# A change to a kernel

A Trainium2 kernel in Tile. Each change is traced through the code before it is run; then its result is given, and at the end why.

## The inputs

From the reference program:

~~~python
D_MODEL = 2048
BATCH = 1
SEQ = 256
DEPTH = 2
DEC_BATCH = 8
DEC_SEQ = 4
PAST_LEN = 2048
PAGE_SIZE = 128
S5_WIDTH = D_MODEL // 2
CONV_WIDTH = D_MODEL - S5_WIDTH
S5_GROUP_CH = 16
S5_GROUPS = S5_WIDTH // S5_GROUP_CH
S5_STATE = 64
IN_COLS = S5_WIDTH + 2 * CONV_WIDTH
CONV_K = 31
D_FF = (11 * D_MODEL) // 4
FFN_K = 3
PE_DIM = 256
LN_EPS = 1e-5
DT_MIN = 1e-3
DT_MAX = 1e-1
ALPHA = (2.0 * DEPTH) ** 0.25
BETA = (8.0 * DEPTH) ** -0.25
kernel_name = "hymba_s5_conformer_convffn_deepnorm_step"
~~~

The reference program's inputs, by name, type and shape:

~~~text
x_prompt: float32 [1, 256, 2048]
x_sample: float32 [8, 4, 2048]
state_s5_re: float32 [2, 8, 64, 64]
state_s5_im: float32 [2, 8, 64, 64]
cache_conv: float32 [2, 8, 30, 1024]
cache_ffn_conv: float32 [2, 8, 2, 11264]
p_prompt: float32 [2, 1, 256, 256]
p_sample: float32 [2, 8, 4, 256]
w_in: float32 [2, 2048, 3072]
s5_lam_re: float32 [2, 64, 64]
s5_lam_im: float32 [2, 64, 64]
s5_log_dt: float32 [2, 64]
s5_b_re: float32 [2, 64, 64, 16]
s5_b_im: float32 [2, 64, 64, 16]
s5_c_re: float32 [2, 64, 16, 64]
s5_c_im: float32 [2, 64, 16, 64]
s5_d: float32 [2, 64, 16]
s5_w_glu: float32 [2, 1024, 1024]
conv_w: float32 [2, 31, 1024]
conv_b: float32 [2, 1024]
conv_ln_g: float32 [2, 1024]
conv_ln_b: float32 [2, 1024]
w_out: float32 [2, 2048, 2048]
ln1_g: float32 [2, 2048]
ln1_b: float32 [2, 2048]
ffn_w_up: float32 [2, 2048, 11264]
ffn_conv_w: float32 [2, 3, 11264]
ffn_conv_b: float32 [2, 11264]
ffn_w_down: float32 [2, 5632, 2048]
ln2_g: float32 [2, 2048]
ln2_b: float32 [2, 2048]
pe_w: float32 [2, 256, 2048]
pe_w_gate: float32 [2, 2048, 2048]
ln3_g: float32 [2, 2048]
ln3_b: float32 [2, 2048]
~~~

## The kernel

This version passes the check below.

~~~python
from contextlib import ExitStack
import concourse.bass as bass
import concourse.tile as tile
from concourse import mybir
from concourse.masks import make_identity
F32 = mybir.dt.float32
F32R = mybir.dt.float32r
I32 = mybir.dt.int32
AF = mybir.ActivationFunctionType
OP = mybir.AluOpType
P = 128
DM = 2048
KD = DM // P
SEQ = 256
NB = 8
NT = 4
TOK = SEQ + NB * NT
DEPTH = 2
GROUPS = 64
ST = 64
CIN = 16
NPAIR = GROUPS // 2
S5C = 8
CVC = 8
CK = 31
FF = 44
FH = (15, 15, 14)
PEK = 2
EPS = 1e-5
ALPHA = (2.0 * DEPTH) ** 0.25
CW = 30 + SEQ + 1
CS = CK - 1 + NT + 1
CBW = CW + NB * CS
STW = CBW - 3
EW = 2 + SEQ + NB * 6
TG = TOK // 3
UB = 8
SB = 8
SPLIT_AHEAD = 2
RAW_BUFS = 4
SUB_BUFS = 5
LO_BUFS = 4
S5_RATE = 2800.0
LOOK = 1
PRM = {}
_o = 0
for _n, _w in (("ln1_g", 16), ("ln1_b", 16), ("ln2_g", 16), ("ln2_b", 16),
               ("conv_b", 8), ("conv_ln_g", 8), ("conv_ln_b", 8), ("s5_d", 8),
               ("ffn_conv_w0", 88), ("ffn_conv_w1", 88), ("ffn_conv_w2", 88), ("ffn_conv_b", 88)):
    PRM[_n] = _o
    _o += _w
NPRM = _o
EPARTS = ((0, 1, 2), (3, 4, 5), (6, 7), (8, 9, 10), (11, 12, 13), (14, 15))
def _order(mat, ms, ks, g):
    ms, ks = list(ms), list(ks)
    out = [(mat, k, m) for k in ks for m in ms[:g]]
    for m in ms[g:]:
        out += [(mat, k, m) for k in ks]
    return out
def layer_phases():
    ph = [("u0", _order("w_in", range(4), range(KD), 4))]
    for j in range(CVC):
        ph.append((f"p{j}", _order("w_in", [8 + j, 16 + j], range(KD), 0)))
        if j == 4:
            ph.append(("u1", _order("w_in", [4, 5], range(KD), 0)))
    ph.append(("u2", _order("w_in", [6], range(KD), 0)))
    ph.append(("u3", _order("w_in", [7], range(KD), 0)))
    ph.append(("oc", _order("w_out", range(KD), range(8, 16), 4)))
    ph.append(("g", _order("s5_w_glu", range(8), range(8), 4)))
    ph.append(("os", _order("w_out", range(KD), range(8), 4)))
    for z, ms in enumerate(EPARTS[:3]):
        ph.append((f"e{z}", _order("pe_w", ms, range(PEK), 0)))
    j0 = 0
    for h, n in enumerate(FH):
        ms = [m for j in range(j0, j0 + n) for m in (j, FF + j)]
        ph.append((f"up{h}", _order("ffn_w_up", ms, range(KD), 4 if h == 0 else 0)))
        ks = list(range(j0, j0 + n))
        dn = [("ffn_w_down", k, m) for m in (0, 1) for k in ks[:-2]]
        dn += [("ffn_w_down", k, m) for m in (0, 1) for k in ks[-2:]]
        dn += _order("ffn_w_down", range(2, KD), ks, 0)
        ph.append((f"dn{h}", dn))
        j0 += n
    for z, ms in enumerate(EPARTS[3:]):
        ph.append((f"e{3 + z}", _order("pe_w", ms, range(PEK), 0)))
    ph.append(("pg", _order("pe_w_gate", range(KD), range(KD), 4)))
    return ph
PHASES = layer_phases()
NBLK = sum(len(b) for _, b in PHASES)
NUNIT = NBLK // UB
assert NUNIT * UB == NBLK
class Core:
    def __init__(self, tc, a, ctx):
        self.tc, self.nc, self.a, self.ctx = tc, tc.nc, a, ctx
        self.bg = []
        self.lz, self.lz_n = None, 0
        self.pos = 0
        self.next_dma = 0
        self.next_hi = 0
        self.next_lo = 0
        self.raw = {}
        self.sub = {}
        self.nblk = DEPTH * NBLK
    def stream_dma(self, upto):
        upto = min(upto, self.nblk // UB - 1)
        while self.next_dma <= upto:
            u = self.next_dma
            t = self.wp.tile([P, UB * P], F32, tag="wraw", name="wraw", bufs=RAW_BUFS)
            self.nc.sync.dma_start(t, self.a["wts"][u])
            self.raw[u] = t
            self.next_dma += 1
    def stream_hi(self, upto):
        upto = min(upto, self.nblk // SB - 1)
        while self.next_hi <= upto:
            s = self.next_hi
            self.stream_dma(s + 1)
            hi = self.wp.tile([P, SB * P], F32R, tag="whi", name="whi", bufs=SUB_BUFS)
            self.nc.scalar.activation(hi, self.raw[s], AF.Copy)
            self.sub[s] = [hi]
            self.next_hi += 1
    def stream_lo(self, upto):
        upto = min(upto, self.nblk // SB - 1)
        while self.next_lo <= upto:
            s = self.next_lo
            self.stream_hi(s)
            lo = self.wp.tile([P, SB * P], F32R, tag="wlo", name="wlo", bufs=LO_BUFS)
            self.nc.vector.tensor_tensor(lo, self.raw.pop(s), self.sub[s][0].bitcast(F32), OP.subtract)
            self.sub[s].append(lo)
            self.next_lo += 1
            self.stream_dma(s + RAW_BUFS)
    def next_block(self):
        s, o = divmod(self.pos, SB)
        if o == 0:
            self.stream_hi(s + SPLIT_AHEAD + 1)
            self.stream_lo(s + SPLIT_AHEAD)
            self.sub.pop(s - 1, None)
            self.tick()
        hi, lo = self.sub[s]
        self.pos += 1
        return hi[:, o * P:(o + 1) * P], lo[:, o * P:(o + 1) * P]
    def start(self, gen, rate):
        b = [gen, rate, 0.0]
        self.bg.append(b)
        return b
    def tick(self):
        for b in list(self.bg):
            b[2] = min(b[2] + b[1], 2 * b[1])
            while b[2] > 0 and self.step(b):
                pass
    def step(self, b):
        try:
            cost = next(b[0])
        except StopIteration:
            if b in self.bg:
                self.bg.remove(b)
            return False
        if cost is None:
            return False
        b[2] -= cost
        return True
    def finish(self, b):
        while b in self.bg:
            self.step(b)
    def pipeline(self, n, stages):
        last = max(d for d, _ in stages)
        for t in range(n + last):
            for d, f in stages:
                if 0 <= t - d < n:
                    f(t - d)
            if t >= last:
                yield
    def lazy(self, gen):
        self.lz, self.lz_n = gen, 0
    def need(self, k):
        while self.lz is not None and self.lz_n <= k + LOOK:
            try:
                next(self.lz)
                self.lz_n += 1
            except StopIteration:
                self.lz = None
    def acc_tile(self):
        return self.ps.tile([P, 512], F32, tag="acc", name="acc", bufs=5)
    def run(self, blocks, xs, evac):
        nc = self.nc
        tot, seen, accs = {}, {}, {}
        for _, k, m in blocks:
            tot[m] = tot.get(m, 0) + 1
            seen[m] = 0
        for _, k, m in blocks:
            hi, lo = self.next_block()
            if m not in accs:
                accs[m] = self.acc_tile()
            out = accs[m][:, :TOK]
            xh, xl = xs(k)
            n = seen[m]
            nc.tensor.matmul(out, hi, xh, start=(n == 0), stop=False)
            nc.tensor.matmul(out, hi, xl, start=False, stop=False)
            nc.tensor.matmul(out, lo, xh, start=False, stop=(n == tot[m] - 1))
            seen[m] += 1
            if seen[m] == tot[m]:
                evac(m, accs.pop(m)[:, :TOK])
    def ln_begin(self, n):
        return {"n": n, "i": 0}
    def ln_tile(self, tag, bufs=1):
        return self.lp.tile([P, TOK], F32, tag=tag, name=tag, bufs=bufs)
    def ln_banks(self, st, n):
        if st["n"] != DM:
            return [self.acc_tile() for _ in range(n)]
        t = self.ps.tile([P, 2, 512], F32, tag="two", name="lnp", bufs=1)
        return [t[:, i] for i in range(n)]
    def ln_acc(self, st, v):
        nc = self.nc
        i = st["i"]
        if i == 0:
            cps = self.ln_banks(st, 1)[0]
            nc.tensor.matmul(cps[:, :TOK], self.ones_1, v, start=True, stop=True)
            st["c"], st["s1"], st["s2"] = self.ln_tile("ln_c"), self.ln_tile("ln_s1"), self.ln_tile("ln_s2")
            nc.scalar.activation(st["c"], cps[:, :TOK], AF.Copy, scale=1.0 / P)
        nc.vector.tensor_tensor(v, v, st["c"], OP.subtract)
        if i == 0:
            nc.scalar.activation(st["s2"], v, AF.Square)
            st["v0"] = v
        else:
            q = self.ln_tile("ln_q", 2)
            nc.scalar.activation(q, v, AF.Square)
            nc.vector.tensor_tensor(st["s1"], st["v0"] if i == 1 else st["s1"], v, OP.add)
            nc.vector.tensor_tensor(st["s2"], st["s2"], q, OP.add)
        st["i"] += 1
    def ln_finish(self, st, fill=None, keep=False):
        nc = self.nc
        fill = fill or (lambda i: None)
        fill(0)
        V = nc.vector
        full, col = (self.ones_d, self.ones_d[:, 0:1]) if st["n"] == DM else (self.ones_v, self.ones_v[:, 0:1])
        b0, b1 = self.ln_banks(st, 2)
        for i, s in enumerate((st["s1"], st["s2"])):
            for z in range(3):
                nc.tensor.matmul(b0[:TG, 3 * i + z:3 * i + z + 1], s[:, TG * z:TG * z + TG], col,
                                 start=True, stop=True)
        nc.tensor.matmul(b1[:, :TOK], full, st["s1"], start=True, stop=True)
        fill(1)
        q, h, y, t = [self.lp.tile([TG, 3], F32, tag=f"ln_n{k}", name=f"ln_n{k}", bufs=1) for k in range(4)]
        yi = self.lp.tile([TG, 3], I32, tag="ln_ni", name="ln_ni", bufs=1)
        V.tensor_copy(q, b0[:TG, 0:3])
        V.tensor_tensor(q, q, q, OP.mult)
        V.scalar_tensor_tensor(q, b0[:TG, 3:6], EPS, q, op0=OP.add, op1=OP.subtract)
        V.tensor_scalar(h, q, 0.5, None, op0=OP.mult)
        V.tensor_scalar(yi, q.bitcast(I32), 1, None, op0=OP.logical_shift_right)
        V.tensor_scalar(yi, yi, -1.0, 1597463007.0, op0=OP.mult, op1=OP.add)
        V.tensor_copy(y, yi.bitcast(F32))
        for _ in range(4):
            V.tensor_tensor(t, y, y, OP.mult)
            V.tensor_tensor(t, t, h, OP.mult)
            V.tensor_scalar(t, t, -1.0, 1.5, op0=OP.mult, op1=OP.add)
            V.tensor_tensor(y, y, t, OP.mult)
        dg = self.lp.tile([TG, 3, TG], F32, tag="ln_dg", name="ln_dg", bufs=1)
        V.tensor_tensor(dg, self.ident[:TG, :TG].rearrange("p (o t) -> p o t", o=1).to_broadcast([TG, 3, TG]),
                        y.rearrange("p (z o) -> p z o", o=1).to_broadcast([TG, 3, TG]), OP.mult)
        nc.tensor.matmul(b0[:, 8:8 + TOK], self.ones_1[:TG], dg.rearrange("p z t -> p (z t)"),
                         start=True, stop=True)
        st["md"], st["r"] = b1[:, :TOK], b0[:, 8:8 + TOK]
        if keep:
            for k, n in (("md", "ln_s1"), ("r", "ln_s2")):
                t = self.ln_tile(n)
                nc.scalar.activation(t, st[k], AF.Copy)
                st[k] = t
        fill(2)
    def ln_sub(self, st, v):
        nc = self.nc
        nc.vector.tensor_tensor(v, v, st["md"], OP.subtract)
    def ln_scale(self, st, v):
        t = self.ln_tile("ln_d", 2)
        self.nc.vector.tensor_tensor(t, v, st["r"], OP.mult)
        return t
    def split_hi(self, k, src, scale=1.0):
        self.nc.scalar.activation(self.xh[k], src, AF.Copy, scale=scale)
    def split_lo(self, k, src, scale=1.0):
        if scale == 1.0:
            self.nc.vector.tensor_tensor(self.xl[k], src, self.xh[k].bitcast(F32), OP.subtract)
        else:
            self.nc.vector.scalar_tensor_tensor(self.xl[k], src, scale, self.xh[k].bitcast(F32),
                                                op0=OP.mult, op1=OP.subtract)
    def split_x(self, k, src, scale=1.0):
        self.split_hi(k, src, scale)
        self.split_lo(k, src, scale)
    def xs(self, k):
        self.need(k)
        return self.xh[k], self.xl[k]
    def prm(self, name, i):
        if name in ("ln3_g", "ln3_b"):
            return self.ln3[:, self.layer, int(name == "ln3_b"), i:i + 1]
        o = PRM[name] + i
        return self.par[:, o:o + 1]
    def ln_layer(self, st, which, fill=None):
        nc = self.nc
        self.ln_finish(st, fill)
        gb = [(self.prm(f"ln{which}_g", m), self.prm(f"ln{which}_b", m)) for m in range(KD)]
        def norm(m):
            t = self.ln_scale(st, self.x32[m])
            g, b = gb[m]
            nc.scalar.activation(self.xh[m], t, AF.Identity, bias=b, scale=g)
            nc.scalar.activation(self.x32[m], t, AF.Identity, bias=b, scale=g)
        def low(m):
            nc.vector.tensor_tensor(self.xl[m], self.x32[m], self.xh[m].bitcast(F32), OP.subtract)
        self.lazy(self.pipeline(KD, ((0, lambda m: self.ln_sub(st, self.x32[m])), (1, norm), (3, low))))
    def setup(self, mp):
        nc, a = self.nc, self.a
        C = DEPTH * NPAIR
        V = nc.vector
        slots = []
        def slot():
            n = len(slots)
            t = mp.tile([P, 2 * TOK], F32, tag="sA" if n % 2 else "sB", name="su", bufs=5)
            slots.append(t)
            return t
        cur = [None, 9]
        def tl(w=C):
            k = -(-w // C)
            if cur[1] + k > 9:
                cur[0], cur[1] = slot(), 0
            o = cur[1] * C
            cur[1] += k
            return cur[0][:, o:o + w]
        par = tl(3 * C)
        nc.sync.dma_start(par, a["s5par"])
        lr, li, ld = par[:, 0:C], par[:, C:2 * C], par[:, 2 * C:3 * C]
        dt, x1, th, em1, s1 = tl(), tl(), tl(), tl(), tl()
        MG = 12582912.0
        def exp_parts(x, y, n, r, acc, si):
            V.tensor_scalar(y, x, -87.0, 88.0, op0=OP.max, op1=OP.min)
            V.tensor_scalar(n, y, 1.4426950408889634, MG, op0=OP.mult, op1=OP.add)
            V.tensor_scalar(n, n, -MG, None, op0=OP.add)
            V.scalar_tensor_tensor(r, n, -0.693145751953125, y, op0=OP.mult, op1=OP.add)
            V.scalar_tensor_tensor(r, n, -1.4286068203094172e-06, r, op0=OP.mult, op1=OP.add)
            V.tensor_scalar(acc, r, 1.0 / 40320.0, None, op0=OP.mult)
            for f in (5040.0, 720.0, 120.0, 24.0, 6.0, 2.0, 1.0):
                V.scalar_tensor_tensor(acc, acc, 1.0 / f, r, op0=OP.add, op1=OP.mult)
            V.tensor_scalar(si.bitcast(I32), n, 127.0, 8388608.0, op0=OP.add, op1=OP.mult)
            return acc, si
        w = [tl() for _ in range(5)]
        p, s = exp_parts(ld, *w)
        V.scalar_tensor_tensor(dt, p, 1.0, s, op0=OP.add, op1=OP.mult)
        V.tensor_tensor(x1, lr, dt, OP.mult)
        V.tensor_tensor(th, li, dt, OP.mult)
        yield 2000.0
        C1 = 0.159149169921875
        C2 = 0.15915494309189535 - C1
        thl, t1, t2, f = tl(), tl(), tl(), tl()
        thr = mp.tile([P, C], F32R, tag="yw", name="thr", bufs=1)
        V.tensor_copy(thr, th)
        thh = thr.bitcast(F32)
        V.tensor_tensor(thl, th, thh, OP.subtract)
        V.tensor_scalar(t1, thh, C1, None, op0=OP.mult)
        V.tensor_scalar(t2, t1, MG, -MG, op0=OP.add, op1=OP.add)
        V.tensor_tensor(t1, t1, t2, OP.subtract)
        V.tensor_scalar(t2, thh, C2, None, op0=OP.mult)
        V.scalar_tensor_tensor(t2, thl, 0.15915494309189535, t2, op0=OP.mult, op1=OP.add)
        V.tensor_tensor(f, t1, t2, OP.add)
        V.tensor_scalar(t2, f, MG, -MG, op0=OP.add, op1=OP.add)
        V.tensor_tensor(f, f, t2, OP.subtract)
        V.tensor_scalar(f, f, 0.49999997, -0.5, op0=OP.min, op1=OP.max)
        V.tensor_scalar(t1, f, 4294967296.0, None, op0=OP.mult)
        V.tensor_copy(self.fint, t1)
        yield 1700.0
        p, s = exp_parts(x1, *w)
        V.scalar_tensor_tensor(self.mag, p, 1.0, s, op0=OP.add, op1=OP.mult)
        V.tensor_tensor(em1, p, s, OP.mult)
        V.tensor_scalar(s1, s, -1.0, None, op0=OP.add)
        V.tensor_tensor(em1, em1, s1, OP.add)
        yield 2000.0
        sn, sh, cm, cs = tl(), tl(), tl(), tl()
        nc.scalar.activation(sn, f, AF.Sin, scale=6.283185307179586)
        nc.scalar.activation(sh, f, AF.Sin, scale=3.141592653589793)
        V.scalar_tensor_tensor(cm, sh, -2.0, sh, op0=OP.mult, op1=OP.mult)
        V.tensor_scalar(cs, cm, 1.0, None, op0=OP.add)
        V.tensor_tensor(self.abr, self.mag, cs, OP.mult)
        V.tensor_tensor(self.abi, self.mag, sn, OP.mult)
        nr, den, qr, qi = tl(), tl(), tl(), tl()
        V.tensor_tensor(nr, em1, cs, OP.mult)
        V.tensor_tensor(nr, nr, cm, OP.add)
        V.tensor_tensor(den, lr, lr, OP.mult)
        V.tensor_tensor(t1, li, li, OP.mult)
        V.tensor_tensor(den, den, t1, OP.add)
        V.reciprocal(den, den)
        V.tensor_tensor(qr, nr, lr, OP.mult)
        V.tensor_tensor(t1, self.abi, li, OP.mult)
        V.tensor_tensor(qr, qr, t1, OP.add)
        V.tensor_tensor(qr, qr, den, OP.mult)
        V.tensor_tensor(qi, self.abi, lr, OP.mult)
        V.tensor_tensor(t1, nr, li, OP.mult)
        V.tensor_tensor(qi, qi, t1, OP.subtract)
        V.tensor_tensor(qi, qi, den, OP.mult)
        yield 2500.0
        tp = self.ps.tile([P, 512], F32, tag="one", name="tp", bufs=1)
        qt = mp.tile([C, 2, P], F32, tag="y5", name="qt", bufs=1)
        for i, q in enumerate((qr, qi)):
            nc.tensor.transpose(tp[:C, i * P:(i + 1) * P], q, self.ident)
        V.tensor_copy(qt, tp[:C, :2 * P].rearrange("p (i x) -> p i x", i=2))
        for i in range(2):
            nc.sync.dma_start(self.q_d[i], qt[:, i])
        assert len(slots) <= 5
        W = S5C * ST
        qg = mp.tile([8, 2, DEPTH, S5C, ST], F32, tag="stack", name="qg", bufs=1)
        for i in range(2):
            src = self.q_d[i].rearrange("(x y) z -> x (y z)", y=4)
            nc.sync.dma_start(qg[:, i].rearrange("g l c p -> g (l c) p"), src.rearrange("x (g p) -> g x p", g=8))
        for l in range(DEPTH):
            bt = [slot()[:, :W] for _ in range(2)]
            qbt = self.ps.tile([P, 2, 512], F32, tag="two", name="qb", bufs=1)
            qb = [qbt[:, i] for i in range(2)]
            for i in range(2):
                nc.sync.dma_start(bt[i], a["s5b"][l, i])
                nc.tensor.matmul(qb[i], self.repl, qg[:, i, l].rearrange("g c p -> g (c p)"), start=True, stop=True)
            bb = [slot()[:, :W] for _ in range(2)]
            w1 = slot()[:, :W]
            V.tensor_tensor(bb[0], qb[0], bt[0], OP.mult)
            V.tensor_tensor(w1, qb[1], bt[1], OP.mult)
            V.tensor_tensor(bb[0], bb[0], w1, OP.subtract)
            yield 1800.0
            V.tensor_tensor(bb[1], qb[0], bt[1], OP.mult)
            V.tensor_tensor(w1, qb[1], bt[0], OP.mult)
            V.tensor_tensor(bb[1], bb[1], w1, OP.add)
            yield 1800.0
            for i in range(2):
                for gs in range(2):
                    bm = slot()[:, :W]
                    V.tensor_scalar(bm, bb[i], self.mask2[:, gs:gs + 1], None, op0=OP.mult)
                    o = (2 * i + gs) * ST
                    nc.sync.dma_start(self.bm_d[l, :, :, o:o + ST].rearrange("c p x -> p c x"),
                                      bm.rearrange("p (c s) -> p c s", c=S5C))
            yield 1400.0
    def tables(self, l):
        nc = self.nc
        for i in range(NPAIR):
            col = l * NPAIR + i
            ph = self.tp.tile([P, TOK], I32, tag="ph", name="ph", bufs=1)
            pc = self.tp.tile([P, TOK], I32, tag="pc", name="pc", bufs=1)
            tb = self.tp.tile([P, 2, TOK], F32, tag="tb", name="tb", bufs=1)
            nc.gpsimd.tensor_tensor(ph, self.tix, self.fint[:, col:col + 1].to_broadcast([P, TOK]), OP.mult)
            nc.gpsimd.tensor_tensor(pc, ph, self.quart.to_broadcast([P, TOK]), OP.add)
            sc = 6.283185307179586 / 4294967296.0
            nc.scalar.activation(tb[:, 1], ph, AF.Sin, scale=sc)
            nc.scalar.activation(tb[:, 0], pc, AF.Sin, scale=sc)
            nc.sync.dma_start(self.tab_d[l, i], tb.rearrange("p a t -> p (a t)"))
            self.tabn[l] = i + 1
            yield 1400.0
    def s5(self, l, mp):
        nc, a = self.nc, self.a
        V, G = nc.vector, nc.gpsimd
        if l == 0:
            yield from self.setup(mp)
        tabs = self.tables(l)
        def tab_upto(i):
            while self.tabn[l] <= min(i, NPAIR - 1):
                next(tabs)
        tab_upto(1)
        fin = mp.tile([P, NPAIR, 2, 9], F32, name="fin", tag="fin")
        h0 = mp.tile([P, NPAIR, 2, NB], F32, name="h0", tag="stb", bufs=2)
        ah = fin[:, :, :, 0:NB]
        hw = mp.tile([P, NPAIR, NB], F32, name="hw", tag="y5")
        nc.sync.dma_start(h0, a["h0"][l])
        sl = slice(l * NPAIR, (l + 1) * NPAIR)
        shp = [P, NPAIR, NB]
        ar = self.abr[:, sl].rearrange("p (c o) -> p c o", o=1).to_broadcast(shp)
        ai = self.abi[:, sl].rearrange("p (c o) -> p c o", o=1).to_broadcast(shp)
        G.tensor_tensor(ah[:, :, 0], h0[:, :, 0], ar, OP.mult)
        G.tensor_tensor(hw, h0[:, :, 1], ai, OP.mult)
        G.tensor_tensor(ah[:, :, 0], ah[:, :, 0], hw, OP.subtract)
        G.tensor_tensor(ah[:, :, 1], h0[:, :, 1], ar, OP.mult)
        G.tensor_tensor(hw, h0[:, :, 0], ai, OP.mult)
        G.tensor_tensor(ah[:, :, 1], ah[:, :, 1], hw, OP.add)
        loads, bus = {}, {}
        def load(i):
            if i >= NPAIR:
                return
            c, q = divmod(i, 4)
            tab_upto(i + 3)
            tb = mp.tile([P, 2, TOK], F32, tag="stb", name="stb", bufs=2)
            nc.sync.dma_start(tb.rearrange("p a t -> p (a t)"), self.tab_d[l, i])
            nc.sync.dma_start(self.bpad[q][32 * q:32 * q + 32], self.bm_d[l, c, 32 * q:32 * q + 32])
            loads[i] = tb
        def decay(i):
            d0 = mp.tile([P, 2 * TOK], F32, tag="sd0", name="sd0", bufs=1)
            col = l * NPAIR + i
            nc.scalar.activation(d0.rearrange("p (r t) -> p r t", r=2),
                                 self.mask01.to_broadcast([P, 2, TOK]), AF.Copy, scale=self.mag[:, col:col + 1])
            return d0
        def inject(i):
            c, q = divmod(i, 4)
            bu = self.ps.tile([P, 2, 512], F32, tag="two", name="bu", bufs=1)
            for r in range(2):
                nc.tensor.matmul(bu[:, r, :TOK], self.bpad[q][:, r * P:(r + 1) * P], self.u32[c],
                                 start=True, stop=True)
            return bu
        def out_mat(c):
            ct = mp.tile([P, 3, P], F32, tag="sct", name="sct", bufs=1)
            nc.sync.dma_start(ct[:, 0:2], a["s5c"][l, c])
            return ct
        def out_neg(ct):
            nc.scalar.activation(ct[:, 2], ct[:, 0], AF.Copy, scale=-1.0)
            nc.scalar.activation(ct[:, 1], ct[:, 1], AF.Copy, scale=-1.0)
        def project(c, ct, hs):
            y = self.ps.tile([P, 512], F32, tag="one", name="y", bufs=1)
            for j, (w, s, r) in enumerate(((0, 1, 0), (1, 1, 1), (1, 0, 0), (2, 0, 1))):
                for z in range(4):
                    nc.tensor.matmul(y[32 * z:32 * z + 32, :TOK], ct[:, w, 32 * z:32 * z + 32],
                                     hs[z][s][:, r], start=(j == 0), stop=(j == 3),
                                     tile_position=(0, 32 * z))
            return y
        def gelu(c, y):
            u = self.u32[c]
            y5 = mp.tile([P, TOK], F32, tag="y5", name="y5", bufs=1)
            w = mp.tile([P, TOK], F32, tag="yw", name="yw", bufs=1)
            V.scalar_tensor_tensor(y5, u, self.prm("s5_d", c), y[:, :TOK], op0=OP.mult, op1=OP.add)
            nc.scalar.activation(w, y5, AF.Square)
            V.tensor_scalar(w, w, 0.044715, 1.0, op0=OP.mult, op1=OP.add)
            V.tensor_tensor(w, w, y5, OP.mult)
            nc.scalar.activation(w, w, AF.Tanh, scale=0.7978845608028654)
            V.scalar_tensor_tensor(u, w, 1.0, y5, op0=OP.add, op1=OP.mult)
            self.gdone.append(c)
        def last(t):
            return t[:, SEQ - 1:TOK:NT]
        load(0)
        load(1)
        d0 = decay(0)
        while 0 not in self.u_ready:
            yield None
        bu = inject(0)
        yield 100.0
        hs, prev = [], None
        for i in range(NPAIR):
            c, q = divmod(i, 4)
            tb = loads.pop(i)
            if q == 0:
                ct = out_mat(c) if prev is None else None
            shp = [P, 2, TOK]
            cosb = tb[:, 0:1].to_broadcast(shp)
            sinb = tb[:, 1:2].to_broadcast(shp)
            A = mp.tile(shp, F32, tag="sA", name="sA", bufs=5)
            B = mp.tile(shp, F32, tag="sB", name="sB", bufs=5)
            V.tensor_tensor(A, bu[:, :, :TOK], cosb, OP.mult)
            V.tensor_tensor(B, bu[:, :, :TOK], sinb, OP.mult)
            V.tensor_tensor(A[:, 0], A[:, 0], B[:, 1], OP.add)
            V.tensor_tensor(A[:, 1], A[:, 1], B[:, 0], OP.subtract)
            first = A[:, :, SEQ:TOK].rearrange("p r (b t) -> p r b t", t=NT)[:, :, :, 0]
            V.tensor_tensor(first, first, ah[:, i], OP.add)
            if i + 1 < NPAIR:
                while (i + 1) // 4 not in self.u_ready:
                    yield None
                bu = inject(i + 1)
            yield 2200.0
            if prev is not None:
                y = project(*prev)
                ct = out_mat(c)
            Af = A.rearrange("p r t -> p (r t)")
            V.tensor_tensor_scan(Af, d0, Af, 0.0, OP.mult, OP.add)
            if i + 1 < NPAIR:
                d0 = decay(i + 1)
            V.tensor_tensor(B, A, cosb, OP.mult)
            V.tensor_tensor(A, A, sinb, OP.mult)
            load(i + 2)
            G.tensor_tensor(fin[:, i, 0], last(B[:, 0]), last(A[:, 1]), OP.subtract)
            G.tensor_tensor(fin[:, i, 1], last(A[:, 0]), last(B[:, 1]), OP.add)
            hs.append((A, B))
            yield 2050.0
            if prev is not None:
                gelu(prev[0], y)
                prev = None
                yield 1400.0
            if q == 3:
                out_neg(ct)
                prev, hs = (c, ct, hs), []
        gelu(prev[0], project(*prev))
        nc.sync.dma_start(a["fin"][l], fin)
    def mixer(self, l, ph):
        nc, a = self.nc, self.a
        V = nc.vector
        with self.tc.tile_pool(name="mx", bufs=1) as mp:
            self.u32 = [mp.tile([P, TOK], F32, name=f"u32_{c}", tag=f"u32_{c}") for c in range(S5C)]
            cvo = [mp.tile([P, TOK], F32, name=f"cvo_{c}", tag=f"cvo_{c}") for c in range(CVC)]
            self.u_ready, self.gdone = set(), []
            scan = self.start(self.s5(l, mp), S5_RATE)
            def ev_u(m, acc):
                nc.scalar.activation(self.u32[m], acc, AF.Copy)
                self.u_ready.add(m)
            self.run(ph["u0"], self.xs, ev_u)
            cst = self.ln_begin(CVC * P)
            stacks, cbuf = {}, {}
            def stack(j):
                cb = cbuf.pop(j)
                d = self.dp.tile([P, CBW], F32, tag="cb_d", name="cb_d", bufs=2)
                nc.sync.dma_start(d, cb)
                out = mp.tile([P, 4, STW], F32, tag="stack", name="stack", bufs=1)
                for s in range(4):
                    nc.sync.dma_start(out[32 * s:32 * s + 32], d[:, s:s + STW].rearrange("(b c) w -> c b w", b=4))
                nc.sync.dma_start(a["convo"][l, j], cb)
                cw = mp.tile([P, 4, 8, 32], F32, tag="cw", name="cw", bufs=1)
                nc.sync.dma_start(cw, a["convw"][l, j])
                stacks[j] = (out, cw)
            def window(t, b, off):
                w = t[:, b, off:off + (NB - 1) * CS + NT]
                return bass.AP(tensor=w.tensor, offset=w.offset, ap=[list(w.ap[0]), [CS, NB], [1, NT]])
            def conv(j):
                st, cw = stacks.pop(j)
                o = self.ps.tile([P, 512], F32, tag="one", name="cvps", bufs=1)
                for k in range(8):
                    for b in range(4):
                        nc.tensor.matmul(o[32 * b:32 * b + 32, :SEQ], cw[:, b, k], st[:, b, 4 * k:4 * k + SEQ],
                                         start=(k == 0), stop=False, tile_position=(0, 32 * b))
                    for b in range(4):
                        nc.tensor.matmul(o[32 * b:32 * b + 32, SEQ:TOK], cw[:, b, k], window(st, b, CW + 4 * k),
                                         start=False, stop=(k == 7), tile_position=(0, 32 * b))
                nc.scalar.activation(cvo[j], o[:, :TOK], AF.Identity, bias=self.prm("conv_b", j))
                self.ln_acc(cst, cvo[j])
            for j in range(CVC):
                cb = mp.tile([P, CBW], F32, tag="cbuf", name="cbuf", bufs=1)
                nc.sync.dma_start(cb, a["convi"][l, j])
                cbuf[j] = cb
                part = {}
                def ev(m, acc):
                    t = mp.tile([P, TOK], F32, tag="cvt", name="cvt", bufs=3)
                    if m < 16:
                        nc.scalar.activation(t, acc, AF.Copy, scale=0.5)
                        part["v"] = t
                        return
                    nc.scalar.activation(t, acc, AF.Tanh, scale=0.5)
                    v = part["v"]
                    V.scalar_tensor_tensor(cb[:, 30:30 + SEQ], t[:, :SEQ], 1.0, v[:, :SEQ],
                                           op0=OP.add, op1=OP.mult)
                    new = cb[:, CW:].rearrange("p (b t) -> p b t", t=CS)[:, :, CK - 1:CK - 1 + NT]
                    V.scalar_tensor_tensor(new, t[:, SEQ:].rearrange("p (b t) -> p b t", t=NT), 1.0,
                                           v[:, SEQ:].rearrange("p (b t) -> p b t", t=NT),
                                           op0=OP.add, op1=OP.mult)
                self.run(ph[f"p{j}"], self.xs, ev)
                if j:
                    conv(j - 1)
                stack(j)
                if j == 4:
                    self.run(ph["u1"], self.xs, ev_u)
            self.run(ph["u2"], self.xs, ev_u)
            conv(CVC - 1)
            self.run(ph["u3"], self.xs, ev_u)
            self.ln_finish(cst, keep=True)
            th = {}
            def c_norm(j):
                t = self.ln_scale(cst, cvo[j])
                nc.scalar.activation(cvo[j], t, AF.Identity, bias=self.prm("conv_ln_b", j),
                                     scale=self.prm("conv_ln_g", j))
                nc.scalar.activation(t, cvo[j], AF.Tanh, scale=0.5)
                th[j] = t
            def c_silu(j):
                V.scalar_tensor_tensor(cvo[j], th.pop(j), 1.0, cvo[j], op0=OP.add, op1=OP.mult)
                self.split_hi(j, cvo[j], 0.5)
            self.lazy(self.pipeline(CVC, ((0, lambda j: self.ln_sub(cst, cvo[j])), (1, c_norm), (2, c_silu),
                                          (3, lambda j: self.split_lo(j, cvo[j], 0.5)))))
            def ev_oc(m, acc):
                V.scalar_tensor_tensor(self.x32[m], self.x32[m], ALPHA, acc, op0=OP.mult, op1=OP.add)
                if m >= 4:
                    while self.gdone:
                        c = self.gdone.pop(0)
                        self.split_x(8 + c, self.u32[c])
            self.run(ph["oc"], lambda k: self.xs(k - 8), ev_oc)
            self.finish(scan)
            while self.gdone:
                c = self.gdone.pop(0)
                self.split_x(8 + c, self.u32[c])
            def ev_g(m, acc):
                t = mp.tile([P, TOK], F32, tag="cvt", name="gt", bufs=3)
                nc.scalar.activation(t, acc, AF.Tanh, scale=0.25)
                V.scalar_tensor_tensor(t, t, 1.0, self.u32[m], op0=OP.add, op1=OP.mult)
                self.split_x(m, t, 0.25)
            self.run(ph["g"], lambda k: self.xs(8 + k), ev_g)
            self.load_p(l)
            st = self.ln_begin(DM)
            def ev_os(m, acc):
                V.tensor_tensor(self.x32[m], self.x32[m], acc, OP.add)
                self.ln_acc(st, self.x32[m])
            self.run(ph["os"], self.xs, ev_os)
        return st
    def load_p(self, l):
        nc = self.nc
        p32 = self.tp.tile([P, PEK, TOK], F32, name="p32", tag="tb", bufs=1)
        nc.sync.dma_start(p32, self.a["pt"][l])
        nc.scalar.activation(self.phi, p32, AF.Copy)
        nc.vector.tensor_tensor(self.plo, p32, self.phi.bitcast(F32), OP.subtract)
    def embed_part(self, ph, z, e):
        self.run(ph[f"e{z}"], lambda k: (self.phi[:, k], self.plo[:, k]),
                 lambda m, acc: self.nc.scalar.activation(e[m % 8], acc, AF.Copy, scale=0.5))
    def ffn(self, l, ph, st, e8):
        nc, a = self.nc, self.a
        V = nc.vector
        with self.tc.tile_pool(name="ff", bufs=1) as fp:
            NH = 2 * max(FH)
            ring = [fp.tile([P, EW], F32, name=f"fe{i}", tag=f"fe{i}") for i in range(3)]
            for t in ring:
                nc.gpsimd.memset(t[:, 0:2], 0.0)
            nh = max(FH)
            hh = [fp.tile([P, TOK], F32R, name=f"hh{i}", tag=f"hh{i}") for i in range(nh)]
            hl = [fp.tile([P, TOK], F32R, name=f"hl{i}", tag=f"hl{i}") for i in range(nh)]
            tabs = self.start(self.tables(l + 1), 300.0) if l + 1 < DEPTH else None
            cnt = [0]
            half = {}
            def samp(t, o, n):
                return t[:, o:o + NB * 6].rearrange("p (b x) -> p b x", x=6)[:, :, :n]
            def ev_up(m, acc):
                e = ring[cnt[0] % 3]
                cnt[0] += 1
                j = m % FF
                z = 2 * (j - j0) + m // FF
                es = e[:, 2 + SEQ:].rearrange("p (b x) -> p b x", x=6)
                nc.gpsimd.tensor_copy(es[:, :, 0:2], cache[:, z])
                nc.scalar.activation(e[:, 2:2 + SEQ], acc[:, :SEQ], AF.Copy)
                nc.scalar.activation(es[:, :, 2:6], acc[:, SEQ:].rearrange("p (b t) -> p b t", t=NT), AF.Copy)
                o = fp.tile([P, EW], F32, tag="fo", name="fo", bufs=3)
                w = EW - 2
                nc.scalar.activation(o[:, :w], e[:, 2:EW], AF.Identity,
                                     bias=self.prm("ffn_conv_b", m), scale=self.prm("ffn_conv_w2", m))
                V.scalar_tensor_tensor(o[:, :w], e[:, 1:EW - 1], self.prm("ffn_conv_w1", m), o[:, :w],
                                       op0=OP.mult, op1=OP.add)
                V.scalar_tensor_tensor(o[:, :w], e[:, 0:EW - 2], self.prm("ffn_conv_w0", m), o[:, :w],
                                       op0=OP.mult, op1=OP.add)
                nc.gpsimd.tensor_copy(stage[:, z, :, 0], e[:, SEQ:EW:6])
                nc.gpsimd.tensor_copy(stage[:, z, :, 1], e[:, SEQ + 1:EW:6])
                if m < FF:
                    half[j] = o
                    return
                g = half.pop(j)
                th = fp.tile([P, EW], F32, tag="fth", name="fth", bufs=3)
                nc.scalar.activation(th[:, :w], g[:, :w], AF.Tanh, scale=0.5)
                V.scalar_tensor_tensor(g[:, :w], th[:, :w], 1.0, g[:, :w], op0=OP.add, op1=OP.mult)
                h = th[:, :TOK]
                V.tensor_tensor(h[:, :SEQ], g[:, :SEQ], o[:, :SEQ], OP.mult)
                V.tensor_tensor(h[:, SEQ:].rearrange("p (b t) -> p b t", t=NT),
                                self.samp4(g), self.samp4(o), OP.mult)
                i = j - j0
                nc.scalar.activation(hh[i], h, AF.Copy, scale=0.5)
                V.scalar_tensor_tensor(hl[i], h, 0.5, hh[i].bitcast(F32), op0=OP.mult, op1=OP.subtract)
            self.ln_layer(st, 1, lambda z: self.embed_part(ph, z, e8))
            st = self.ln_begin(DM)
            def ev_d0(m, acc):
                V.scalar_tensor_tensor(self.x32[m], self.x32[m], ALPHA, acc, op0=OP.mult, op1=OP.add)
            def ev_dn(m, acc):
                V.tensor_tensor(self.x32[m], self.x32[m], acc, OP.add)
                if last:
                    self.ln_acc(st, self.x32[m])
            j0 = 0
            for h, n in enumerate(FH):
                last = h == len(FH) - 1
                cache = fp.tile([P, NH, NB, 2], F32, name="fcache", tag="fcache")
                nc.sync.dma_start(cache[:, :2 * n], a["ffni"][l][:, j0:j0 + n].rearrange("p j g b t -> p (j g) b t"))
                stage = fp.tile([P, NH, 9, 2], F32, name="fstage", tag="fstage")
                self.run(ph[f"up{h}"], self.xs, ev_up)
                nc.sync.dma_start(a["ffno"][l][:, j0:j0 + n].rearrange("p j g b t -> p (j g) b t"), stage[:, :2 * n])
                self.run(ph[f"dn{h}"], lambda k: (hh[k - j0], hl[k - j0]), ev_d0 if h == 0 else ev_dn)
                j0 += n
            if tabs:
                self.finish(tabs)
        return st
    def samp4(self, t):
        w = t[:, SEQ + 2:SEQ + 2 + (NB - 1) * 6 + NT]
        return bass.AP(tensor=w.tensor, offset=w.offset, ap=[list(w.ap[0]), [6, NB], [1, NT]])
    def embed(self, l, ph, st, e8):
        nc, a = self.nc, self.a
        V = nc.vector
        with self.tc.tile_pool(name="pg", bufs=1) as ep:
            e = e8 + [ep.tile([P, TOK], F32, name=f"e{m}", tag=f"e{m}") for m in range(8, KD)]
            self.ln_layer(st, 2, lambda z: self.embed_part(ph, 3 + z, e[8:]))
            st3 = self.ln_begin(DM)
            def ev(m, acc):
                t = ep.tile([P, TOK], F32, tag="et", name="et", bufs=2)
                nc.scalar.activation(t, acc, AF.Tanh, scale=0.5)
                V.scalar_tensor_tensor(t, t, 1.0, e[m], op0=OP.add, op1=OP.mult)
                V.scalar_tensor_tensor(self.x32[m], self.x32[m], ALPHA, t, op0=OP.mult, op1=OP.add)
                self.ln_acc(st3, self.x32[m])
            self.run(ph["pg"], self.xs, ev)
        if l + 1 < DEPTH:
            self.ln_layer(st3, 3)
            return
        self.ln_finish(st3)
        def out(m):
            t = self.ln_scale(st3, self.x32[m])
            nc.scalar.activation(self.x32[m], t, AF.Identity, bias=self.prm("ln3_b", m), scale=self.prm("ln3_g", m))
            nc.sync.dma_start(a["y"][m], self.x32[m])
        for _ in self.pipeline(KD, ((0, lambda m: self.ln_sub(st3, self.x32[m])), (1, out))):
            pass
    def build(self):
        nc, tc, a = self.nc, self.tc, self.a
        ctx = self.ctx
        self.pp = ctx.enter_context(tc.tile_pool(name="pp", bufs=1))
        self.wp = ctx.enter_context(tc.tile_pool(name="wp", bufs=1))
        self.lp = ctx.enter_context(tc.tile_pool(name="lp", bufs=1))
        self.tp = ctx.enter_context(tc.tile_pool(name="tp", bufs=1))
        self.ps = ctx.enter_context(tc.tile_pool(name="ps", bufs=1, space=bass.MemoryType.PSUM))
        self.dp = ctx.enter_context(tc.tile_pool(name="dp", bufs=1, space=bass.MemoryType.DRAM))
        pp = self.pp
        self.x32 = [pp.tile([P, TOK], F32, name=f"x32_{k}") for k in range(KD)]
        self.xh = [pp.tile([P, TOK], F32R, name=f"xh_{k}") for k in range(KD)]
        self.xl = [pp.tile([P, TOK], F32R, name=f"xl_{k}") for k in range(KD)]
        self.ones_v = pp.tile([P, P], F32, name="ones_v")
        self.ones_d = pp.tile([P, P], F32, name="ones_d")
        self.ones_1 = pp.tile([P, P], F32, name="ones_1")
        self.ident = pp.tile([P, P], F32, name="ident")
        self.quart = pp.tile([P, 1], I32, name="quart")
        self.tix = pp.tile([P, TOK], I32, name="tix")
        self.mask01 = pp.tile([P, 1, TOK], F32, name="mask01")
        self.bpad = [pp.tile([P, 256], F32, name=f"bpad{q}") for q in range(4)]
        for k in range(0, 4):
            nc.sync.dma_start(self.x32[k], a["xt"][k])
        self.stream_dma(0)
        for k in range(4, KD):
            nc.sync.dma_start(self.x32[k], a["xt"][k])
        nc.vector.memset(self.ones_v, 1.0 / (CVC * P))
        nc.vector.memset(self.ones_d, 1.0 / DM)
        nc.vector.memset(self.ones_1, 1.0)
        make_identity(nc, self.ident)
        nc.gpsimd.memset(self.quart, 1 << 30)
        nc.gpsimd.iota(self.tix[:, :SEQ], pattern=[[1, SEQ]], base=0, channel_multiplier=0)
        nc.gpsimd.iota(self.tix[:, SEQ:], pattern=[[0, NB], [1, NT]], base=0, channel_multiplier=0)
        nc.gpsimd.memset(self.mask01, 1.0)
        nc.gpsimd.memset(self.mask01[:, 0, 0:1], 0.0)
        nc.gpsimd.memset(self.mask01[:, 0, SEQ:TOK:NT], 0.0)
        for q in range(4):
            nc.gpsimd.memset(self.bpad[q], 0.0)
        self.lazy(self.pipeline(KD, ((0, lambda k: self.split_hi(k, self.x32[k])),
                                     (1, lambda k: self.split_lo(k, self.x32[k])))))
        self.ln3 = pp.tile([P, DEPTH, 2, KD], F32, name="ln3")
        nc.sync.dma_start(self.ln3, a["ln3"])
        self.mask2 = pp.tile([P, 2], F32, name="mask2")
        self.repl = pp.tile([8, P], F32, name="repl")
        nc.sync.dma_start(self.mask2, a["mask2"])
        nc.sync.dma_start(self.repl, a["repl"])
        self.tabn = [0] * DEPTH
        C = DEPTH * NPAIR
        self.mag = pp.tile([P, C], F32, name="mag")
        self.abr = pp.tile([P, C], F32, name="abr")
        self.abi = pp.tile([P, C], F32, name="abi")
        self.fint = pp.tile([P, C], I32, name="fint")
        self.phi = pp.tile([P, PEK, TOK], F32R, name="phi")
        self.plo = pp.tile([P, PEK, TOK], F32R, name="plo")
        self.bm_d = self.dp.tile([DEPTH, S5C, P, 256], F32, name="bm_d")
        self.tab_d = self.dp.tile([DEPTH, NPAIR, P, 2 * TOK], F32, name="tab_d")
        self.q_d = self.dp.tile([2, C, P], F32, name="q_d")
        ph = dict(PHASES)
        for l in range(DEPTH):
            self.layer = l
            self.par = pp.tile([P, NPRM], F32, name="par", tag="par", bufs=1)
            nc.sync.dma_start(self.par, a["prm"][l])
            st = self.mixer(l, ph)
            with tc.tile_pool(name="e8", bufs=1) as ep:
                e8 = [ep.tile([P, TOK], F32, name=f"e{m}", tag=f"e{m}") for m in range(8)]
                st = self.ffn(l, ph, st, e8)
                self.embed(l, ph, st, e8)
        assert self.pos == self.nblk
def hybrid_kernel(tc, a):
    with tc.manual_schedule(), ExitStack() as ctx:
        Core(tc, a, ctx).build()
def _pack(inp):
    import numpy as np
    f = {k: np.asarray(v, dtype=np.float32) for k, v in inp.items()}
    o = {}
    wts = np.empty((DEPTH, NUNIT, P, UB, P), np.float32)
    seq = [b for _, bl in PHASES for b in bl]
    for mat in sorted({b[0] for b in seq}):
        idx = np.array([i for i, b in enumerate(seq) if b[0] == mat])
        ks = np.array([seq[i][1] for i in idx])
        ms = np.array([seq[i][2] for i in idx])
        for l in range(DEPTH):
            w = f[mat][l]
            w = w.reshape(w.shape[0] // P, P, w.shape[1] // P, P).transpose(0, 2, 1, 3)
            wts[l, idx // UB, :, idx % UB, :] = w[ks, ms]
    o["wts"] = wts.reshape(DEPTH * NUNIT, P, UB * P)
    def feat(xp, xs):
        x = np.concatenate([xp.reshape(SEQ, -1), xs.reshape(NB * NT, -1)], 0)
        return np.ascontiguousarray(x.T)
    o["xt"] = feat(f["x_prompt"], f["x_sample"]).reshape(KD, P, TOK)
    o["pt"] = np.stack([feat(f["p_prompt"][l], f["p_sample"][l]).reshape(PEK, P, TOK).transpose(1, 0, 2)
                        for l in range(DEPTH)])
    prm = np.zeros((DEPTH, P, NPRM), np.float32)
    for l in range(DEPTH):
        def put(name, v):
            v = v.reshape(-1, P).T
            prm[l, :, PRM[name]:PRM[name] + v.shape[1]] = v
        for n in ("ln1_g", "ln1_b", "ln2_g", "ln2_b", "conv_b", "conv_ln_g", "conv_ln_b",
                  "ffn_conv_b", "s5_d"):
            put(n, f[n][l])
        for t in range(3):
            put(f"ffn_conv_w{t}", f["ffn_conv_w"][l, t])
    o["prm"] = prm
    o["ln3"] = np.stack([f[n].reshape(DEPTH, KD, P) for n in ("ln3_g", "ln3_b")], 1).transpose(3, 0, 1, 2)
    def st(v):
        return v.reshape(DEPTH, NPAIR, 2, ST).transpose(2, 3, 0, 1).reshape(P, DEPTH * NPAIR)
    ld = np.broadcast_to(f["s5_log_dt"][..., None], (DEPTH, GROUPS, ST))
    o["s5par"] = np.stack([st(f["s5_lam_re"]), st(f["s5_lam_im"]), st(ld)], 1)
    o["s5b"] = np.stack([f[n].reshape(DEPTH, S5C, 8, ST, CIN).transpose(0, 2, 4, 1, 3).reshape(DEPTH, P, S5C * ST)
                         for n in ("s5_b_re", "s5_b_im")], 1)
    c = np.zeros((DEPTH, S5C, 2, ST, 2, 4, 2, CIN), np.float32)
    for i, n in enumerate(("s5_c_re", "s5_c_im")):
        v = f[n].reshape(DEPTH, S5C, 4, 2, CIN, ST)
        for gs in range(2):
            c[:, :, gs, :, i, :, gs, :] = v[:, :, :, gs].transpose(0, 1, 4, 2, 3)
    o["s5c"] = c.reshape(DEPTH, S5C, P, 2, P)
    o["h0"] = np.stack([f[n].reshape(DEPTH, NB, NPAIR, 2, ST).transpose(0, 3, 4, 2, 1).reshape(DEPTH, P, NPAIR, NB)
                        for n in ("state_s5_re", "state_s5_im")], 3)
    cw = np.zeros((DEPTH, CVC, 4, 32, 4, 8, 32), np.float32)
    w = np.zeros((DEPTH, 32, CVC * P), np.float32)
    w[:, :CK] = f["conv_w"]
    w = w.reshape(DEPTH, 8, 4, CVC, 4, 32).transpose(0, 3, 2, 5, 4, 1)
    for i in range(32):
        cw[:, :, :, i, :, :, i] = w[:, :, :, i]
    o["convw"] = cw.reshape(DEPTH, CVC, P, 4, 8, 32)
    cv = np.zeros((DEPTH, CVC, P, CBW), np.float32)
    cc = f["cache_conv"].reshape(DEPTH, NB, CK - 1, CVC, P).transpose(0, 3, 4, 1, 2)
    for b in range(NB):
        cv[..., CW + b * CS:CW + b * CS + CK - 1] = cc[:, :, :, b]
    o["convi"] = cv
    o["ffni"] = f["cache_ffn_conv"].reshape(DEPTH, NB, 2, 2, FF, P).transpose(0, 5, 4, 3, 1, 2)
    m2 = np.zeros((P, 2), np.float32)
    for g in range(8):
        m2[g * CIN:(g + 1) * CIN, g % 2] = 1.0
    o["mask2"] = m2
    rp = np.zeros((8, P), np.float32)
    for g in range(8):
        rp[g, g * CIN:(g + 1) * CIN] = 1.0
    o["repl"] = rp
    return {k: np.ascontiguousarray(v) for k, v in o.items()}
OUTS = {
    "y": (KD, P, TOK),
    "fin": (DEPTH, P, NPAIR, 2, 9),
    "convo": (DEPTH, CVC, P, CBW),
    "ffno": (DEPTH, P, FF, 2, 9, 2),
}
def _unpack(r):
    import numpy as np
    y = r["y"].reshape(DM, TOK)
    yp = np.ascontiguousarray(y[:, :SEQ].T).reshape(1, SEQ, DM)
    ys = np.ascontiguousarray(y[:, SEQ:].T).reshape(NB, NT, DM)
    fin = r["fin"].reshape(DEPTH, 2, ST, NPAIR, 2, 9).transpose(4, 0, 5, 3, 1, 2)
    fin = np.ascontiguousarray(fin).reshape(2, DEPTH, 9, GROUPS, ST)
    co = r["convo"]
    cp = np.ascontiguousarray(co[..., SEQ:SEQ + CK - 1].transpose(0, 3, 1, 2)).reshape(DEPTH, 1, CK - 1, CVC * P)
    cs = co[..., CW:].reshape(DEPTH, CVC, P, NB, CS)[..., NT:NT + CK - 1]
    cs = np.ascontiguousarray(cs.transpose(0, 3, 4, 1, 2)).reshape(DEPTH, NB, CK - 1, CVC * P)
    ff = np.ascontiguousarray(r["ffno"].transpose(0, 4, 5, 3, 2, 1)).reshape(DEPTH, 9, 2, 2 * FF * P)
    return (yp, ys, fin[0][:, :1], fin[1][:, :1], cp, ff[:, :1],
            fin[0][:, 1:], fin[1][:, 1:], cs, ff[:, 1:])
def kernel(**inputs):
    import concourse.bacc as _bacc
    from concourse.bass_utils import run_bass_kernel_spmd as _run
    nc = _bacc.Bacc("TRN2", target_bir_lowering=False, num_devices=1)
    packed = _pack(inputs)
    arrays, a = {}, {}
    for name, v in packed.items():
        arrays[f"in_{name}_dram"] = v
        a[name] = nc.dram_tensor(f"in_{name}_dram", v.shape, F32, kind="ExternalInput").ap()
    for i, (name, shape) in enumerate(OUTS.items()):
        a[name] = nc.dram_tensor(f"out_{i}_dram", shape, F32, kind="ExternalOutput").ap()
    with tile.TileContext(nc) as tc:
        hybrid_kernel(tc, a)
    r = _run(nc, [arrays], core_ids=[0])
    return _unpack({name: r.results[0][f"out_{i}_dram"] for i, name in enumerate(OUTS)})
~~~

## The check

Each version is built for the chip and then run in the instruction-level simulator with its race detector on. The run must end, and the outputs must be finite and agree with the reference within bounds. A version can fail by a data race, a semaphore race, a deadlock, NaN or inf, wrong values, a read of memory that it has not written, or a refusal by the build. The simulator fills memory that was never written with NaN and refuses most reads of bytes that still belong to an earlier tile. Tile gives a tile its slot at its first write; tiles of one tag take their slots in the order in which the code first writes them, while other ready work may be reordered; a deadlock over slots is found when the kernel is built.

## Change 1, to the kernel above

~~~diff
--- before.py
+++ after.py
@@ -40,7 +40,8 @@
 RAW_BUFS = 4
 SUB_BUFS = 5
 LO_BUFS = 4
-S5_RATE = 2800.0
+S5_RATE = 1400.0
+TICK = 4
 LOOK = 1
 PRM = {}
 _o = 0
@@ -133,6 +134,7 @@
             self.stream_hi(s + SPLIT_AHEAD + 1)
             self.stream_lo(s + SPLIT_AHEAD)
             self.sub.pop(s - 1, None)
+        if o % TICK == 0:
             self.tick()
         hi, lo = self.sub[s]
         self.pos += 1
@@ -539,15 +541,16 @@
             B = mp.tile(shp, F32, tag="sB", name="sB", bufs=5)
             V.tensor_tensor(A, bu[:, :, :TOK], cosb, OP.mult)
             V.tensor_tensor(B, bu[:, :, :TOK], sinb, OP.mult)
+            yield 1340.0
             V.tensor_tensor(A[:, 0], A[:, 0], B[:, 1], OP.add)
             V.tensor_tensor(A[:, 1], A[:, 1], B[:, 0], OP.subtract)
             first = A[:, :, SEQ:TOK].rearrange("p r (b t) -> p r b t", t=NT)[:, :, :, 0]
             V.tensor_tensor(first, first, ah[:, i], OP.add)
+            yield 820.0
             if i + 1 < NPAIR:
                 while (i + 1) // 4 not in self.u_ready:
                     yield None
                 bu = inject(i + 1)
-            yield 2200.0
             if prev is not None:
                 y = project(*prev)
                 ct = out_mat(c)
@@ -555,13 +558,14 @@
             V.tensor_tensor_scan(Af, d0, Af, 0.0, OP.mult, OP.add)
             if i + 1 < NPAIR:
                 d0 = decay(i + 1)
+            yield 680.0
             V.tensor_tensor(B, A, cosb, OP.mult)
             V.tensor_tensor(A, A, sinb, OP.mult)
             load(i + 2)
             G.tensor_tensor(fin[:, i, 0], last(B[:, 0]), last(A[:, 1]), OP.subtract)
             G.tensor_tensor(fin[:, i, 1], last(A[:, 0]), last(B[:, 1]), OP.add)
             hs.append((A, B))
-            yield 2050.0
+            yield 1340.0
             if prev is not None:
                 gelu(prev[0], y)
                 prev = None
@@ -603,6 +607,8 @@
                 st, cw = stacks.pop(j)
                 o = self.ps.tile([P, 512], F32, tag="one", name="cvps", bufs=1)
                 for k in range(8):
+                    if k % 2:
+                        self.tick()
                     for b in range(4):
                         nc.tensor.matmul(o[32 * b:32 * b + 32, :SEQ], cw[:, b, k], st[:, b, 4 * k:4 * k + SEQ],
                                          start=(k == 0), stop=False, tile_position=(0, 32 * b))
@@ -696,7 +702,7 @@
             nh = max(FH)
             hh = [fp.tile([P, TOK], F32R, name=f"hh{i}", tag=f"hh{i}") for i in range(nh)]
             hl = [fp.tile([P, TOK], F32R, name=f"hl{i}", tag=f"hl{i}") for i in range(nh)]
-            tabs = self.start(self.tables(l + 1), 300.0) if l + 1 < DEPTH else None
+            tabs = self.start(self.tables(l + 1), 150.0) if l + 1 < DEPTH else None
             cnt = [0]
             half = {}
             def samp(t, o, n):
~~~

### Trace

1. The diff, hunk by hunk.
- Constants: `S5_RATE` 2800 → 1400, new `TICK = 4`.
- `next_block`: `tick()` runs at `o % TICK == 0`, so at o = 0 and 4 of each 8-block unit.
- `s5` loop: the first half of a pair yields 1340 and 820, the second 680 and 1340. The yield that stood after `inject` is gone. Touched: tags sA, sB, sd0, stb, sct, y5 and yw (`gelu`), ph, pc and tb (through `load`), and PSUM "two" (bu) and "one" (y).
- `conv`: `self.tick()` at k = 1, 3, 5, 7, between matmuls into `o` (PSUM "one", `bufs=1`).
- `ffn`: tables rate 300 → 150, touching ph, pc, tb and `tab_d`.

2. Names and banks. `TICK` is a module constant, and 4 divides 8. PSUM use is acc 5 + one 1 + two 2 = 8 banks, unchanged. There is no new operand, tile or SBUF byte.

3. `next_block`: does a tick at o = 4 disturb the weight tiles? `hi, lo = self.sub[s]` is read after the tick, and `sub` is filled at o = 0 and popped only for s-1. A background step touches neither wraw, whi nor wlo. The half-unit tick leaves the stream alone.

4. `s5` split: `yield 1340.0` falls after both reads of `bu`. The "two" tag then sees no new tile until `inject(i + 1)`, since `cst` takes acc tiles (`st["n"] != DM`) and the `lnp` tiles come after `self.finish(scan)`. For sA/sB, four tiles are held for `prev` plus one current, 5 of 5. The sixth comes after `project(*prev)`, as before. sd0 is rewritten by `decay(i + 1)` after the scan that reads it; the stb load stays behind the last read of `tb`. These close.

5. `ffn` rate: steps cost 1400 against +150 per tick on twice as many ticks, so the pace is the same. `self.finish(tabs)` drains the rest before layer 1 reads `tab_d`. No fault there.

6. `conv`: `o` is first written at k = 0, and its last matmul (k = 7) and the read `nc.scalar.activation(cvo[j], o[:, :TOK], ...)` come after the ticks. `project` allocates `y` under the same tag "one" with `bufs=1`. Question: can a tick inside `conv` reach `project`? That needs the budget run by hand. Name the steps of pair i: a 1340, b 820, c 680 (inject, project when q = 0 and i > 0, scan), d 1340, g 1400 (gelu, at q = 0 and i > 0).

7. Start. Setup costs 18200 and u0 gives 16 × 1400 = 22400, so the generator waits on `u_ready` and the budget reaches the cap 2800. p0 tick 1: 2800, inject 100, a0, b0, c0 → -140. Ticks 2 to 8 end with d2 at -40.
- p1: a3 b3 | c3 | d3 | a4 b4 | c4 with project (-60) | d4 | g (0) | a5 b5 (-760). Here y opens and closes within the run.
- conv(0): c5 (-40) | d5 a6 (-1320) | b6 (-740) | c6 (-20). For i = 5 and 6 `prev` is None, so there is no project.

8. p2: d6 a7 | b7 | c7 | d7 a8 | b8 | c8 project, d8 | g | a9 (-1260). conv(1): b9 | c9 d9 | a10 | b10 (-660); no project.
- p3: c10 d10 | a11 | b11 | c11 d11 | a12 | b12 | c12 project, d12 | g (-1240). conv(2): a13 | b13 | c13 d13 | a14 (-1160); clean.
- p4: b14 | c14 d14 | a15 | b15 (-560) | 840, and c15 wants u_ready 4, which u1 supplies later. It yields None through conv(3); the budget caps at 2800.

9. u1, 8 ticks: m = 4 is evacuated after 16 blocks, so ticks 1 to 4 idle. Tick 5: c15 d15 a16 (-560). Tick 6: b16, c16 project (-660). Tick 7: d16. Tick 8: g (-600).
- p5: a17 (-540) | b17 c17 (-640) | d17 | a18 (-520) | b18 c18 (-620) | d18 | a19 (-500) | b19 c19 (-600).
- conv(4): k = 1: 800, d19 (-540). Now q = 3, so `prev, hs = (c, ct, hs), []`. k = 3: 860, a20 (-480). k = 5: 920, b20 → 100, then c20 with `y = project(*prev)` → -580. k = 7: d20 (-520).

So at k = 5 of conv(4) the code writes the y matmuls between the matmuls of k = 4 and k = 5 into cvps.

10. Consequence. `y`'s first write needs the only "one" slot. That slot is released after cvps's last accessor, the ACT read that follows the k = 7 matmul. On TensorE the y matmuls stand before k = 5..7 of cvps in code order, and the Trainium skill's TensorE page states that MATMULs start and complete in program order. If the queue is issued in code order, y waits for cvps and cvps's remaining matmuls wait behind y: a cycle over the slot.

11. Could anything pull the k = 5..7 matmuls ahead? They need only `st`, `cw` and `o`, so no data dependence forces the cycle; a scheduler that moves ready work would escape. The kernel runs under `with tc.manual_schedule()`, and its hand-staged `pipeline` and `tick` interleave is meaningful only if code order is kept. The body of `manual_schedule` is not printed, so this stays the uncertain point.

12. Did the earlier code meet this? Its ticks lay only in `next_block`, so cvps was never open across a step. Tracing old y lifetimes at 2800: c4 and g fell at ticks 14 and 15 (conv(0) after 16), c8/g at 21 and 22, c12/g both at 28, c16/g at 34 and 35, c20/g both at 41. All closed before a conv, so the earlier code gives no evidence that such an overlap is survivable.

13. Weighing. Bank conflicts and stale reads are closed by the tag's slot wait, and values do not change. The fault found is the open cvps in conv(4) overtaken by y on a one-slot tag, reached deterministically in layer 0. The forecast is a slot deadlock found at build; a pass remains possible if ready matmuls are reordered.

Verdict before the run: it deadlocks (chance of passing: 30 in 100).

### Result

The version deadlocked.

~~~text
DeadlockException: Deadlock detected!
Tile sct_2693 (needed by I-2694, InstDMACopy from kernel.py::498) is waiting for a slot of tag 'sct' (without tag= or offset=, a tile's tag is its name) of pool 'mx' (bufs=1); all of that tag's slots are held by sct_2338.
Tile y_2676 (needed by I-2677, InstMatmult from kernel.py::507) is waiting for a slot of tag 'one' of pool 'ps' (bufs=1); all of that tag's slots are held by cvps_2608.
If the tiles on a line above must be live at the same time, raise bufs= for their tag or give some of them another tag.
  line 962, in kernel: with tile.TileContext(nc) as tc:
~~~

## Trying a fix

Step 9 found this fault at k = 5 of conv(4), and step 10 its cycle: y_2676 waits for cvps_2608, which holds the only "one" slot. sct_2693 is a follower: sct_2338 stays held until the blocked `project` has read it. This repair gives the open `cvps` a slot that no background step requests.

~~~diff
--- before.py
+++ after.py
@@ -606,5 +606,5 @@
             def conv(j):
                 st, cw = stacks.pop(j)
-                o = self.ps.tile([P, 512], F32, tag="one", name="cvps", bufs=1)
+                o = self.acc_tile()
                 for k in range(8):
                     if k % 2:
~~~

Every `conv` stands between calls of `run`, whose accumulators are already evacuated, and no s5 or tables step takes an "acc" tile, so one of the five slots serves. Tag "one" then holds only tp and y, and each `gelu` precedes the next `project`. PSUM stays at 8 banks, and `start=(k == 0)` still clears each quadrant. The new ticks all stay. The remaining risk is another fault behind the deadlock in the finer interleave; none was found in the code. Chance of passing: 90 in 100.

The patched version passed the check.

The run confirms that moving the convolution to `acc` ends the deadlock and that the check finds no second fault behind it; the patched version was not run on a chip. The patch cures the fault, adds no ordering wait beyond the tag's own, and keeps every new tick. It gives up one of the five `acc` slots while a convolution is open, so the next accumulators have fewer free. No other place needs mending.

## Why change 1 failed

A tile in a one-slot tag frees its slot only after its last accessor. If another tile of that tag is first written between those accesses on the same in-order engine, and the schedule keeps code order, the two wait for each other. The message and the `bufs=1` of both tiles decide the case. Before the change ticks came only from `next_block`, and by recount each y was read before the next `conv`.

On a chip. The build stops while the instructions are being ordered, so no program exists and nothing reaches a chip.

The trace in hindsight. The forecast was right. Steps 9 and 10 decided it and hold.

Recounting the budgets of steps 7 to 9 (-140, -760, -660, -1160, 2800, -600, -580) and the old tick numbers of step 12 gives the same values.

Step 11 rested on the unprinted body of `manual_schedule`. The result settles that the ready k = 5 to 7 matmuls were not pulled ahead of y. Step 10 did not follow the second waiter, `sct`, which the message adds as a consequence. The patched version leaves the budgets as they are, so the overlap with `project` remains and is harmless once the tags differ.

To carry over. When a background generator is stepped inside a sequence that holds a partly written tile, list every tag the generator can claim in a step and run the budget to see whether a claim can find all slots of its tag held by tiles that still have accesses later in code order. With `bufs=1` the one open tile is enough.
